# A change to a kernel

A Trainium2 kernel in raw Bass. Each change is traced through the code before it is run; then its result is given, and at the end why.

## The inputs

From the reference program:

~~~python
D_MODEL = 2048
BATCH = 1
SEQ = 256
DEPTH = 1
N_BRANCH = 4
BRANCH_WIDTH = D_MODEL // 4
LRU_WIDTH = BRANCH_WIDTH
LRU_BLOCKS = 8
LRU_BLOCK_DIM = LRU_WIDTH // LRU_BLOCKS
LRU_CONV = 4
LRU_C = 8.0
POOL_WIDTH = BRANCH_WIDTH
POOL_WINDOWS = (2, 4, 8, 16)
POOL_GROUPS = 4
POOL_GROUP_DIM = POOL_WIDTH // POOL_GROUPS
SCONV_WIDTH = BRANCH_WIDTH
SCONV_K = 3
ATTN_HEADS = 8
HEAD_DIM = BRANCH_WIDTH // ATTN_HEADS
ATTN_WIDTH = ATTN_HEADS * HEAD_DIM
Q_BLOCK = 128
D_FF = 4 * D_MODEL
EPS = 1e-6
IN_SIZES = (LRU_WIDTH, POOL_WIDTH, 3 * SCONV_WIDTH, 3 * ATTN_WIDTH, ATTN_HEADS, N_BRANCH * D_MODEL)
N_IN = sum(IN_SIZES)
HEAD_DIM_2 = 64
A_HEADS = 8
A_WIDTH = A_HEADS * HEAD_DIM_2
DILATED_PAIRS = ((128, 1), (512, 4), (2048, 16))
B_WIDTH = 512
CONV_WIDTH = 31
C_Q_HEADS = 16
C_KV_HEADS = 2
C_WIDTH = C_Q_HEADS * HEAD_DIM_2
C_WINDOW = 128
MIX_WIDTH = A_WIDTH + B_WIDTH + C_WIDTH
IN_WIDTH = sum(IN_WIDTHS)
D_FF_2 = -(-(8 * D_MODEL) // (3 * 256)) * 256
BLOCK = 128
def setup_inputs(seed=0):
    out = dict(first_inputs(seed))
    for name, value in second_inputs(seed + 1).items():
        if name != "x":
            out[name + "_2"] = value
    return out
def setup_inputs(seed=0):
    import zlib
    import numpy as np
    out = dict(_drawn_inputs(seed))
    spreads = {}
    factors = {'lru_br': 8.0,
     'lru_bi': 8.0,
     'q_norm_g': 4.522,
     'k_norm_g': 4.631,
     'norm1_g_2': 8.0,
     'a_q_g_2': 8.0,
     'a_k_g_2': 8.0,
     'conv_b_2': 26.001,
     'conv_ln_g_2': 45.395,
     'conv_ln_b_2': 43.936,
     'c_q_g_2': 8.0,
     'c_k_g_2': 8.0,
     'c_sinks_2': 129.716,
     'norm2_g_2': 6.291}
    for name, (base, spread) in spreads.items():
        noise = np.random.default_rng([zlib.crc32(name.encode()), seed]).standard_normal(out[name].shape)
        drawn = base * np.exp(spread * noise) if base else spread * noise
        out[name] = __import__('jax').numpy.asarray(drawn.astype(out[name].dtype))
    for name, factor in factors.items():
        out[name] = (out[name] * factor).astype(out[name].dtype)
    return out
~~~

## The kernel

This version passes the check below. Parts that the changes do not touch are left out, as marked.

~~~python
from contextlib import ExitStack
import numpy as np
import concourse.bass as bass
from concourse import mybir
F32 = mybir.dt.float32
F32R = mybir.dt.float32r
I32 = mybir.dt.int32
ALU = mybir.AluOpType
ACT = mybir.ActivationFunctionType
AX = mybir.AxisListType
P = 128
T = 256
MT = T // P
D = 2048
KT = D // P
NW = 512
UK = 4
UN = KT // UK
# ... lines 19 to 22 left out
CT = W // P
# ... lines 24 to 39 left out
R_CONV, R_CONVB, R_BR, R_BI, R_LAM, R_PSCALE, R_SC = 0, 4, 5, 6, 7, 8, 9
# ... lines 41 to 64 left out
def build(nc, t, out):
    ctx = ExitStack()
    with ctx:
        sem = lambda name: ctx.enter_context(nc.semaphore(name))
        base = -(-nc.sbuf_base // 32) * 32
        room = (nc.sbuf_usable_end - base) // KB - 1
        ctx.enter_context(nc.sbuf_tensor("arena", [P, room * 256], F32))
        def at(name, kb, shape, dtype=F32):
            return nc.alloc_sbuf_tensor_at(name, shape, dtype, offset=base + int(kb * KB))
        raw = at("raw", 0, [P, RAW, UK, NW])
        whi = at("whi", 32, [P, SPL, UK, NW], F32R)
        wlo = at("wlo", 48, [P, SPL, UK, NW], F32R)
        opA_hi = at("opA_hi", 64, [P, KT, T], F32R)
        opA_lo = at("opA_lo", 80, [P, KT, T], F32R)
        opB_hi = at("opB_hi", 96, [P, KT, T], F32R)
        opB_lo = at("opB_lo", 112, [P, KT, T], F32R)
        xres = at("xres", 128, [P, MT, D])
# ... lines 82 to 88 stand in the diff
        ones = at("ones", c0 + 1, [P, P])
        mask = at("mask", c0 + 1.5, [P, T])
        par = at("par", c0 + 2.5, [P, CT, NPAR])
# ... lines 92 to 97 stand in the diff
        f_heads = at("f_heads", c0 + 8.25 + 21, [P, T])
        c1 = c0 + 8.25
        used = [0]
        def small(n):
            used[0] += n
            assert used[0] <= 384
            return smalls[:, used[0] - n:used[0]]
        sumsq = small(8).rearrange("p (m c) -> p m c", m=MT)
        msq, rms, rstd = small(2), small(2), small(2)
        ftok = small(16)
        sp_neg, sp_abs, sp_e, sp_t, sp_r, sp_s, sp_s2, sp_p, logf = [small(16) for _ in range(9)]
        l_neg, l_abs, l_e, l_t, l_r, l_s, l_s2, l_p, l_c, l_c2 = [small(4) for _ in range(10)]
        recip_count = small(16 * CT).rearrange("p (g t) -> p g t", g=CT)
# ... lines 111 to 116 stand in the diff
        xaT = at("xaT", c1, [P, CT, LP + T])
        xpT = at("xpT", c1 + 4.25, [P, CT, PP + T])
        zT = at("zT", c1 + 8.75, [P, CT, SP_ + T])
        gbT = at("gbT", c1 + 13, [P, CT, T])
        lru_u = at("lru_u", c1 + 17, [P, CT, T])
# ... lines 122 to 141 left out
        tp = ctx.enter_context(nc.psum_tensor("tp", [P, 2, NW], F32))
        sd = ctx.enter_context(nc.psum_tensor("sd", [P, 2, NW], F32))
# ... lines 144 to 172 left out
        gain2 = at("gain2", c1, [P, D])
# ... lines 174 to 186 left out
        turned = sem("turned")
        op_hi = sem("op_hi")
        op_lo = sem("op_lo")
        staged = sem("staged")
        x_in = [sem(f"x_in{j}") for j in range(UN)]
# ... lines 192 to 198 stand in the diff
        rc_ready = sem("rc_ready")
        rows_in, bc_in, f_in, sw_in = sem("rows_in"), sem("bc_in"), sem("f_in"), sem("sw_in")
        par_turned, par_ready = sem("par_turned"), sem("par_ready")
        stored = sem("stored")
        side_turned = sem("side_turned")
# ... lines 204 to 217 left out
        qk_done, s_ready, max_ready, p_ready, p_turned, pT_ready, pv_done = [
            sem("at_" + n) for n in ("qk", "s", "max", "p", "turn", "pT", "pv")]
# ... lines 220 to 233 left out
        class Chain:
            def __init__(self, eng, s):
                self.eng, self.s, self.n = eng, s, 0
            def mark(self, ins):
                ins.then_inc(self.s, 1)
# ... lines 239 to 242 left out
            def done(self, ins):
                self.need(self.mark(ins))
# ... lines 245 to 260 left out
        def hi_unit(eng, group, j, cols=NW):
# ... lines 262 to 264 left out
            for half in range(HV):
                k = halves[half]
                eng.activation(whi[:, j % SPL, k, 0:cols], raw[:, j, k, 0:cols], ACT.Copy).then_inc(hi_split, 1)
        def lo_unit(eng, group, j, cols=NW):
            for half in range(HV):
                k = halves[half]
                eng.wait_ge(hi_split, group * (UN * HV) + j * HV + half + 1)
                eng.tensor_tensor(wlo[:, j % SPL, k, 0:cols], raw[:, j, k, 0:cols],
                                  whi[:, j % SPL, k, 0:cols].bitcast(F32), ALU.subtract).then_inc(lo_split, 1)
        def unit_products(eng, group, j, pair, hi, lo, kt, first, last, cols=NW, mid=None):
            s = j % SPL
            for half in range(HV):
# ... lines 277 to 281 left out
                for i in tiles:
                    for m in range(MT):
                        eng.matmul(acc[:, pair, m, 0:cols], hi[:, kt + i, m * P:(m + 1) * P], whi[:, s, i, 0:cols],
# ... lines 285 to 288 left out
                for i in tiles:
                    for m in range(MT):
                        mm = eng.matmul(acc[:, pair, m, 0:cols], hi[:, kt + i, m * P:(m + 1) * P], wlo[:, s, i, 0:cols],
# ... lines 292 to 300 left out
        def turn(eng, src, before):
            for m in range(MT):
                if not (isinstance(before, int) and before == 0):
                    eng.wait_ge(op_lo, before + m - 1)
                for c in range(CT):
                    tr = eng.transpose(tp[:, m, c * P:(c + 1) * P], src(m, c), ident[:, :])
                tr.then_inc(turned, 1)
        def turned_hi(eng, before, hi, kt):
            for m in range(MT):
                eng.wait_ge(turned, before + m + 1)
                eng.activation(hi[:, kt:kt + CT, m * P:(m + 1) * P],
                               tp[:, m].rearrange("p (c t) -> p c t", c=CT), ACT.Copy).then_inc(op_hi, 1)
        def turned_lo(eng, before, hi, lo, kt):
            for m in range(MT):
                eng.wait_ge(op_hi, before + m + 1)
                eng.tensor_tensor(lo[:, kt:kt + CT, m * P:(m + 1) * P],
                                  tp[:, m].rearrange("p (c t) -> p c t", c=CT),
                                  hi[:, kt:kt + CT, m * P:(m + 1) * P].bitcast(F32),
                                  ALU.subtract).then_inc(op_lo, 1)
        G_GATE0, G_LOOP, G_OUT, G_UP0, G_DLOOP, G_DLAST = 8, 13, 28, 32, 36, 60
        R_GATE0, R_LOOP, R_OUT, R_UP0, R_DLOOP, R_DLAST = 8, 16, 40, 44, 48, 72
        T_XN, T_YD, T_MERGED, T_XN2, T_HID, T_XN3 = 0, 8, 10, 18, 26, 58
# ... lines 323 to 348 left out
        attentions = [Attention(
            0, lambda h: qT[0:AUG, h, :], lambda h: kT[0:AUG, h, :], lambda h, kt: v_sb[:, kt, h * HD:(h + 1) * HD],
            lambda tile: tp[:, tile], (scores, probs, probsT), (negmax, rowsum, rinv), mask)]
        def windowed(a):
            return Attention(
                a, lambda h: pair_of(q2T[:, a - 1], h), lambda h: kwT[(h % 2) * HD:(h % 2 + 1) * HD, a - 1, :],
                lambda h, kt: kv_tok[:, kt, P + (a - 1) * HD:P + a * HD], lambda tile: tp[:, 0],
                (scores2, probs2, probsT2), [x[:, a - 1] for x in (negmax2, rowsum2, rinv2)], win_mask,
                (nsink[:, (a - 1) * HEADS:a * HEADS], sink_e[:, a - 1]))
        attentions += [windowed(1), windowed(2), Attention(
            3, lambda h: pair_of(q2T[:, 0], h), lambda h: pair_of(kdT, h),
            lambda h, kt: vd_sb[:, kt, h * HD:(h + 1) * HD], lambda tile: tp[:, 0],
# ... lines 361 to 379 left out
        def chunk(n, width=NW):
            return slice(n * width, (n + 1) * width) if isinstance(n, int) else bass.ds(n * width, width)
# ... lines 382 to 384 left out
        def _(sp):
            def rows_load():
                for r, name in ((R_CONV, "lru_conv_w"), (R_SC, "sconv_w"), (R_CONV2, "conv_w_2")):
                    w = t[name][0]
                    sp.dma_start(rows_par[r:r + w.shape[0], :], w).then_inc(rows_in, 16)
                for r, name in ((R_CONVB, "lru_conv_b"), (R_BR, "lru_br"), (R_BI, "lru_bi"), (R_LAM, "lru_lambda"),
                                (R_PSCALE, "pool_scale"), (R_CONV2B, "conv_b_2"), (R_LNG, "conv_ln_g_2"),
                                (R_LNB, "conv_ln_b_2")):
                    sp.dma_start(rows_par[r:r + 1, :], t[name]).then_inc(rows_in, 16)
                for r, name in ((R_AQG, "a_q_g_2"), (R_CQG, "c_q_g_2"), (R_AKG, "a_k_g_2"), (R_CKG, "c_k_g_2")):
                    sp.dma_start(rows_par[r:r + 1, :].rearrange("p (h d) -> p h d", d=HD),
                                 t[name].unsqueeze(1).to_broadcast([1, W // HD, HD])).then_inc(rows_in, 16)
            def broadcast_load():
                sp.dma_start(f_raw[:, :, :], w_in[:, :, IN_F:IN_GATE]).then_inc(f_in, 16)
                for c, name in ((B_QG, "q_norm_g"), (B_KG, "k_norm_g"), (B_FB, "forget_b"), (B_SINK, "c_sinks_2")):
                    n = t[name].shape[1]
                    sp.dma_start(bcast[:, c:c + n], t[name][0].partition_broadcast(P)).then_inc(bc_in, 16)
            def group_weights_load():
                sp.wait_ge(pads, 2)
                for dst, name in ((wr_sb, "lru_wr"), (wi_sb, "lru_wi")):
                    for b in range(2):
                        sp.dma_start(dst[b * HD:(b + 1) * HD, :, b * HD:(b + 1) * HD],
# ... lines 407 to 421 stand in the diff
            for k in range(NB):
                load_unit(sp, G_GATE0 + NB, k, w_br, CT * k, 0)
            for i in range(3):
                for k in range(NB):
                    for j in range(UN):
                        load_unit(sp, G_LOOP + k + i * 5, j, w_in, UK * j, i * NW + (IN_GATE + k * D + NW))
                for k in range(NB):
                    load_unit(sp, G_LOOP + NB + i * 5, k, w_br, CT * k, i * NW + NW)
            for n in range(UN):
                for j in range(UN):
                    load_unit(sp, G_OUT + n, j, w_out, UK * j, n * NW)
            for c in range(UN):
                for j in range(UN):
                    load_unit(sp, G_UP0 + c, j, w_up, UK * j, c * NW)
            def down_loads(g, q):
                for n in range(UN):
                    for j in range(UN):
                        load_unit(sp, g + n, j, w_dn[:, q * KT:(q + 1) * KT] if isinstance(q, int) else
                                  w_dn[:, bass.ds(q * KT, KT)], UK * j, n * NW)
            for i in range(3):
                down_loads(G_DLOOP + i * 8, i)
                for c in range(UN):
                    for j in range(UN):
                        load_unit(sp, G_DLOOP + UN + c + i * 8, j, w_up, UK * j, i * D + (D + c * NW))
            down_loads(G_DLAST, 3)
            for r, col in enumerate(HEAD2):
                for j in range(UN):
                    load_unit(sp, G_HEAD2 + r, j, w_in2, UK * j, col, head2_cols(col))
            for u, (kt, n, _, _) in enumerate(OUT2):
                load_unit(sp, G_OUT2 + u // UN, u % UN, w_out2, kt, n * NW)
            def pair_loads(g, col):
                for w in (w_gate2, w_up2):
                    for j in range(UN):
                        load_unit(sp, g, j, w, UK * j, col)
# ... lines 456 to 458 left out
            for n in range(UN):
                for k in range(CH2_FIRST):
                    u = n * CH2_FIRST + k
                    load_unit(sp, G_PAIR0 + 2 * CH2_FIRST + u // UN, u % UN, w_dn2, UK * k, n * NW)
            for i in range(2):
                for c in range(CH2_LOOP):
                    pair_loads(i * LOOP2_RUNS + (G_LOOP2 + 2 * c), i * (CH2_LOOP * NW) + (CH2_FIRST + c) * NW)
                for n in range(UN):
                    for j in range(UN):
                        rows = w_dn2[:, bass.ds(i * (CH2_LOOP * CT) + CH2_FIRST * CT, CH2_LOOP * CT)]
                        load_unit(sp, i * LOOP2_RUNS + (G_LOOP2 + 2 * CH2_LOOP + n), j, rows, UK * j, n * NW)
            for n in range(UN):
                for m in range(MT):
                    sp.wait_ge(read_dve, (READERS.count("D") - UN + n) * MT + m + 1)
                    sp.dma_start(out[0, m * P:(m + 1) * P, chunk(n)], xres[:, m, chunk(n)]).then_inc(stored, 16)
            sp.wait_ge(stored, UN * MT * 16)
        @block.gpsimd
        def _(pool):
            own = Chain(pool, pool_own)
            n0 = own.mark(pool.memset(ident[:, :], 0.0))
# ... lines 479 to 482 left out
            pool.affine_select(out=ident[:, :], in_=ident[:, :], compare_op=ALU.not_equal, fill=1.0, base=0,
# ... lines 484 to 501 left out
            for g in range(CT):
# ... lines 503 to 510 left out
                pool.tensor_tensor(xpT[:, g, PP:], dst[:, PP:], xpT[:, g, PP:], ALU.subtract).then_inc(pooled, 1)
# ... lines 512 to 529 left out
            def merge(n):
                for k in range(1, NB):
                    run = R_GATE0 + n * 2 * NB + NB + k
                    pool.wait_ge(read_dve, readers_before(run + 1, "D") * MT)
                    if k > 1:
                        pool.wait_ge(merged_ready, n * (NB - 1) + k - 1)
                    pool.tensor_tensor(xres[:, :, chunk(n)], xres[:, :, chunk(n)], stage[:, :, :],
# ... lines 537 to 539 left out
            def gained(run, n, gain=gainB):
                pool.wait_ge(read_dve, readers_before(run + 1, "D") * MT)
                for m in range(MT):
                    pool.tensor_tensor(stage[:, m, :], xres[:, m, chunk(n)], gain[:, chunk(n)],
# ... lines 544 to 581 left out
            for n in range(UN):
                if n:
                    pool.wait_ge(turned, T_XN4 + n * MT)
                gained(R_OUT2 + 2 * UN + n, n, gain2)
        @block.scalar
        def _(act):
            def evac(run, out, func=ACT.Copy, done=None, cols=NW):
                act.wait_ge(units_used, UN * (run + 1) if done is None else done)
                for m in range(MT):
                    act.activation(out(m), acc[:, run % 2, m, 0:cols], func, scale=rstd[:, m:m + 1]).then_inc(read_act, 1)
            def relu_evac(run, done):
                evac(run, lambda m: stage[:, m, :], ACT.Relu, done)
            def side_copy(n, out):
                act.wait_ge(side_turned, n + 1)
                rows = out.shape[0]
                act.activation(out, tp[0:rows, n % 2].rearrange("p (c t) -> p c t", c=CT), ACT.Copy).then_inc(side_read, 1)
            def channel_copy(n, dst, pad):
# ... lines 599 to 605 stand in the diff
                    act.activation(junk[:, m, :], xres[:, m, chunk(n)], ACT.Square,
                                   accum_out=sumsq[:, m, n:n + 1]).then_inc(sq_done, 1)
            def norm_root(norm):
                act.wait_ge(msq_done, norm + 1)
                act.activation(rms[:, :], msq[:, :], ACT.Sqrt).then_inc(rms_done, 1)
            def head_root_of(n):
# ... lines 612 to 623 left out
            def copy_probsT(a, g):
# ... lines 625 to 627 left out
                act.activation(a.probsT[:, :], sd[:, 1, :], ACT.Copy).then_inc(pT_ready, 1)
            def attention_side(a, s):
                s = s - A0[a.set]
                if 2 <= s < 2 + len(GROUPS):
                    exps(a, s - 2)
                if 4 <= s < 4 + len(GROUPS):
                    copy_probsT(a, s - 4)
                if a.sinks and s in (5, 9):
                    tile = int(s == 9)
# ... lines 637 to 648 stand in the diff
                if s == 3:
                    act.wait_ge(f_in, 16)
                    act.activation(f_hi[:, :, :], f_raw[:, :, :], ACT.Copy).then_inc(f_split, 1)
                if s == 4:
                    act.wait_ge(rstd_done, 1)
                    evac(0, lambda m: stage[:, m, :])
                    act.wait_ge(par_turned, 1)
                    act.activation(par[:, :, :], sd[:, 0, 0:CT * NPAR].rearrange("p (c r) -> p c r", c=CT),
                                   ACT.Copy).then_inc(par_ready, 1)
                if s == 5:
                    act.wait_ge(f_mm, 1)
                    act.activation(f_heads[0:HEADS, :], sd[0:HEADS, 1, 0:T], ACT.Copy).then_inc(f_rows, 1)
                if s == 6:
                    act.wait_ge(f_mm, 2)
                    for m in range(MT):
                        act.activation(ftok[:, m * HEADS:(m + 1) * HEADS], sd[:, 1, T + m * HEADS:T + (m + 1) * HEADS],
                                       ACT.Copy, scale=rstd[:, m:m + 1]).then_inc(f_tok, 1)
                    channel_copy(0, xaT, LP)
                if s == 8:
                    evac(1, lambda m: stage[:, m, :])
                    act.wait_ge(f_abs, 1)
                    act.activation(sp_e[:, :], sp_abs[:, :], ACT.Exp, scale=-1.0).then_inc(f_exp, 1)
                    act.wait_ge(lam_abs, 1)
                    act.activation(l_e[:, :], l_abs[:, :], ACT.Exp, scale=-1.0).then_inc(lam_exp, 1)
# ... lines 673 to 676 left out
                if s == 13:
                    act.wait_ge(lru_mm, 1)
                    for c in range(CT):
                        act.activation(lru_r[:, c, :], sd[:, c // 2, (c % 2) * T:(c % 2 + 1) * T], ACT.Sigmoid,
                                       bias=par[:, c, R_BR:R_BR + 1]).then_inc(r_ready, 1)
                if s == 16:
                    act.wait_ge(lru_mm, 2)
                    for c in range(CT):
                        act.activation(lru_g[:, c, :], sd[:, c // 2, (c % 2) * T:(c % 2 + 1) * T], ACT.Sigmoid,
                                       bias=par[:, c, R_BI:R_BI + 1]).then_inc(g_ready, 1)
                if s == 17:
                    act.wait_ge(z_ready, CT)
                    for c in range(CT):
                        act.activation(lru_r[:, c, :], lru_r[:, c, :], ACT.Exp, scale=l_c[:, c:c + 1]).then_inc(a_ready, 1)
# ... lines 691 to 700 left out
                if s == 25:
                    act.wait_ge(h_ready, CT)
                    act.activation(opB_hi[:, 0:CT, :], lru_u[:, :, :], ACT.Copy).then_inc(y_hi, 1)
                if s == 26:
                    head_root_of(0)
                    act.wait_ge(pool_mm, 1)
                    for c in range(CT):
                        act.activation(opB_hi[:, CT + c, :], sd[:, c // 2, (c % 2) * T:(c % 2 + 1) * T], ACT.Copy,
                                       scale=par[:, c, R_PSCALE:R_PSCALE + 1]).then_inc(y_hi, 1)
# ... lines 710 to 714 left out
                if s == 31:
                    act.wait_ge(sc_gated, 1)
                    act.activation(opB_hi[:, 2 * CT:3 * CT, :], lru_z[:, :, :], ACT.Copy).then_inc(y_hi, 1)
# ... lines 718 to 735 left out
                if s == 48:
                    evac(R_GATE0 + 3, lambda m: gates[:, 3, m, :], ACT.Sigmoid)
                    turned_hi(act, T_YD, opB_hi, 3 * CT)
# ... lines 739 to 743 left out
            def merged_hi(c):
                turned_hi(act, T_MERGED + c * MT, opA_hi, c * CT)
                act.dma_start(xres[:, :, chunk(c)],
                              t["x"][0].rearrange("(m p) d -> p m d", p=P)[:, :, chunk(c)]).then_inc(x_back[c], 16)
                if c == 0:
                    act.dma_start(gainB[:, :], t["norm_mlp_g"][0].partition_broadcast(P)).then_inc(gain_in[0], 16)
# ... lines 750 to 761 left out
            for n in range(UN):
                for j in range(UN):
# ... lines 764 to 766 left out
                    if n and j == 0:
                        act.wait_ge(read_dve, readers_before(R_OUT + n, "D") * MT)
# ... lines 769 to 771 left out
            for c in range(UN):
                for j in range(UN):
                    hi_unit(act, G_UP0 + c, j)
                    if j == 0 and c == 0:
                        act.wait_ge(read_dve, readers_before(R_UP0, "D") * MT)
# ... lines 777 to 782 left out
                    if j == 3 and c == 1:
                        act.wait_ge(staged, 4 * MT)
                        act.dma_start(gainB[:, :], t["norm1_g_2"][0].partition_broadcast(P)).then_inc(gain_in[1], 16)
# ... lines 786 to 800 left out
            for n in range(UN):
                for j in range(UN):
# ... lines 803 to 807 left out
                    if n and j == 0:
                        act.wait_ge(read_dve, readers_before(R_DLAST + n, "D") * MT)
# ... lines 810 to 814 left out
            def tp_copy(name, out, scale=1.0):
                b, n = tp_use(name)
                act.wait_ge(tp_full[b], n + 1)
                act.activation(out, tp[:, b].rearrange("p (c t) -> p c t", c=CT), ACT.Copy,
                               scale=scale).then_inc(tp_free[b], 1)
# ... lines 820 to 828 left out
            def mix_turned_hi(name, a, m):
# ... lines 830 to 832 left out
                act.activation(opA_hi[:, kt:kt + CT, m * P:(m + 1) * P], tp[:, b].rearrange("p (c t) -> p c t", c=CT),
                               ACT.Copy).then_inc(mix_hi, 1)
# ... lines 835 to 837 left out
            def side2(s):
                if s == 0:
                    act.wait_ge(read_dve, readers_before(R_HEAD2, "D") * MT)
# ... lines 841 to 861 left out
                if s == 31:
                    b, n = tp_use("n1")
                    act.wait_ge(tp_free[b], n + 1)
                    for c in range(CT):
                        act.activation(silT[:, c, :], silT[:, c, :], ACT.Silu, bias=par[:, c, R_LNB:R_LNB + 1],
                                       scale=par[:, c, R_LNG:R_LNG + 1]).then_inc(silu_done, 1)
                    act.wait_ge(silu_done, CT)
                if s == 31:
                    act.activation(opA_hi[:, K_CONV:K_CONV + CT, :], silT[:, :, :], ACT.Copy).then_inc(conf_hi, 1)
                if s == 34:
                    act.wait_ge(conf_lo, 1)
                    act.dma_start(gain2[:, :], t["norm2_g_2"][0].partition_broadcast(P)).then_inc(gain_in[2], 16)
# ... lines 874 to 880 left out
                if 10 <= s < 9 + len(TAPS_ACT):
                    for k in range(TAPS_ACT[s - 10], TAPS_ACT[s - 9]):
# ... lines 883 to 889 left out
                        for c in range(CT):
                            act.activation(tap_ring[:, e % 2, c, :], hT[:, c, k:k + T], ACT.Copy,
                                           scale=par[:, c, R_CONV2 + k:R_CONV2 + k + 1]).then_inc(tap_made, 1)
# ... lines 893 to 910 left out
                if 46 <= s <= 49:
                    n = s - 46
                    act.wait_ge(read_dve, readers_before(R_OUT2 + 2 * UN + n + 1, "D") * MT)
# ... lines 914 to 919 left out
            def gate_evac(run, done, i=0):
                act.wait_ge(read_dve, i * (2 * CH2_LOOP * MT) + readers_before(run, "D") * MT)
                evac(run, lambda m: silu_gate[:, m, :], ACT.Silu, done)
            for r in range(2 * CH2_FIRST):
                for j in range(UN):
# ... lines 925 to 931 left out
                    if r and r % 2 == 0 and j == 2:
                        turned_hi(act, T_HID2 + (r // 2 - 1) * MT, opA_hi, (r // 2 - 1) * CT)
            for u in range(CH2_FIRST * UN):
                hi_unit(act, G_PAIR0 + 2 * CH2_FIRST + u // UN, u % UN)
                if u == 2:
                    turned_hi(act, T_HID2 + (CH2_FIRST - 1) * MT, opA_hi, (CH2_FIRST - 1) * CT)
            for i in range(2):
                for r in range(LOOP2_RUNS):
                    for j in range(UN):
# ... lines 941 to 944 left out
                        if r % 2 == 0 and 1 <= c <= CH2_LOOP and j == 2:
                            before = T_HID2 + (CH2_FIRST + c - 1) * MT
                            turned_hi(act, i * (CH2_LOOP * MT) + before, opA_hi, (c - 1) * CT)
        @block.tensor
        def _(pe):
            def products(group, run, j, hi, lo, kt, mid=None):
                if j == 0:
                    pair_free(pe, run)
                unit_products(pe, group, j, run % 2, hi, lo, kt, j == 0, j == UN - 1, mid=mid)
            def stage_operand(c, before, staged_by):
                pe.wait_ge(staged, staged_by)
                turn(pe, lambda m, b: stage[:, m, b * P:(b + 1) * P], before)
            def side_turn(n, blocks):
                if n < 2:
                    pe.wait_ge(op_lo, T_YD)
                else:
                    pe.wait_ge(side_read, n - 1)
                for c, b in enumerate(blocks):
                    w = b.shape[1]
                    tr = pe.transpose(tp[0:w, n % 2, c * P:(c + 1) * P], b, ident[:, :])
# ... lines 965 to 971 left out
            def lru_products(w):
                for c in range(CT):
                    mm = pe.matmul(sd[:, c // 2, (c % 2) * T:(c % 2 + 1) * T], w[:, c, :], lru_u[:, c, :],
                                   start=True, stop=True)
                mm.then_inc(lru_mm, 1)
            def qk(a, g):
# ... lines 978 to 981 left out
                for i, h in enumerate(heads):
                    mm = pe.matmul(sd[:, 0, i * width:(i + 1) * width], a.q(h)[:, tile * P:(tile + 1) * P],
                                   a.k(h)[:, 0:width], start=True, stop=True)
                mm.then_inc(qk_done, 1)
            def turn_probs(a, g):
# ... lines 987 to 989 left out
                for b in range(CT):
                    tr = pe.transpose(sd[:, 1, b * P:(b + 1) * P], a.probs[:, g % 2, b * P:(b + 1) * P], ident[:, :])
# ... lines 992 to 1005 left out
                    pv_wait(s - 4)
                    pv(a, s - 4)
            def attention_mid(a, s):
                if 3 <= s - A0[a.set] < 3 + len(GROUPS):
                    turn_probs(a, s - A0[a.set] - 3)
# ... lines 1011 to 1016 stand in the diff
                    tr.then_inc(par_turned, 1)
                if s == 3:
                    pe.wait_ge(f_split, 2)
                    for kt in range(KT):
                        o = sd[0:HEADS, 1, 0:T]
                        pe.matmul(o, f_hi[:, kt, :], opA_hi[:, kt, :], start=kt == 0, stop=False)
                        pe.matmul(o, f_lo[:, kt, :], opA_hi[:, kt, :], start=False, stop=False)
                        mm = pe.matmul(o, f_hi[:, kt, :], opA_lo[:, kt, :], start=False, stop=kt == KT - 1)
                    mm.then_inc(f_mm, 1)
                if s == 4:
                    pe.wait_ge(f_rows, 1)
                    for m in range(MT):
                        tr = pe.transpose(sd[:, 1, T + m * HEADS:T + (m + 1) * HEADS], f_heads[0:HEADS, m * P:(m + 1) * P],
                                          ident[0:HEADS, 0:HEADS])
# ... lines 1031 to 1036 left out
                if s == 9:
                    pe.wait_ge(f_log, 1)
                    pe.matmul(sd[:, 1, 0:HEADS], tri[:, :], logf[:, 0:HEADS], start=True, stop=True)
                    pe.matmul(sd[:, 1, HEADS:2 * HEADS], tri[:, :], logf[:, HEADS:2 * HEADS], start=True, stop=False)
                    pe.matmul(sd[:, 1, HEADS:2 * HEADS], ones[:, :], logf[:, 0:HEADS],
# ... lines 1042 to 1056 left out
                if s == 24:
                    pe.wait_ge(pooled, CT)
                    pe.wait_ge(g_ready, CT)
                    for c in range(CT):
                        mm = pe.matmul(sd[:, c // 2, (c % 2) * T:(c % 2 + 1) * T], pw_sb[:, c, :],
# ... lines 1062 to 1068 left out
                    aug_turn(12 + 2 * (s - 33), k_aug, s - 33)
                attention_side(attentions[0], s,
                               lambda tile: pe.wait_ge(side_read, 14 + 2 * tile),
                               lambda g: pe.wait_ge(side_read, 16))
                if s == 47:
                    pe.wait_ge(o_ready, MT)
# ... lines 1075 to 1082 stand in the diff
                if s < UN - 1:
# ... lines 1084 to 1089 stand in the diff
                        xn_ready(j)
                    products(r, r, j, opA_hi, opA_lo, UK * j, lambda: mid(r * UN + j))
                    side(r * UN + j)
            for k in range(NB):
                if k == 0:
                    pe.wait_ge(y_lo, 6)
                if k == NB - 1:
                    pe.wait_ge(op_lo, T_MERGED)
                pair_free(pe, R_GATE0 + NB + k)
                unit_products(pe, G_GATE0 + NB, k, k % 2, opB_hi, opB_lo, CT * k, True, True)
            def merged_turn(c):
                pe.wait_ge(merged_ready, (NB - 1) * (c + 1))
                turn(pe, lambda m, b: xres[:, m, c * NW + b * P:c * NW + (b + 1) * P], T_MERGED + c * MT)
            def gate_turn(i, last=False):
                for k in range(NB):
                    for j in range(UN):
                        if j == 0:
                            pair_free(pe, R_LOOP + k, i, NB, NB)
                        unit_products(pe, G_LOOP + k + i * 5, j, k % 2, opA_hi, opA_lo, UK * j, j == 0, j == UN - 1)
# ... lines 1109 to 1116 left out
            for n in range(UN):
                for j in range(UN):
                    if n == 0:
                        xn_ready(j, T_MERGED)
                    products(G_OUT + n, R_OUT + n, j, opA_hi, opA_lo, UK * j)
# ... lines 1122 to 1135 left out
            for i in range(3):
                for r in range(2 * UN):
                    down = r < UN
                    for j in range(UN):
                        if j == 0:
                            pair_free(pe, R_DLOOP + r, i, UN, UN)
                        if r == 0:
                            pe.wait_ge(op_lo, i * (UN * MT) + T_HID + (j + 1) * MT)
                        unit_products(pe, i * (2 * UN) + G_DLOOP + r, j, r % 2, opA_hi if down else opB_hi,
                                      opA_lo if down else opB_lo, UK * j, j == 0, j == UN - 1)
# ... lines 1146 to 1150 left out
            for n in range(UN):
                for j in range(UN):
                    if n == 0:
                        xn_ready(j, T_HID + 12 * MT)
                    products(G_DLAST + n, R_DLAST + n, j, opA_hi, opA_lo, UK * j)
# ... lines 1156 to 1159 left out
            def tp_turn(name, blocks):
# ... lines 1161 to 1163 left out
                for c, x in enumerate(blocks):
                    tr = pe.transpose(tp[:, b, c * P:(c + 1) * P], x, ident[:, :])
# ... lines 1166 to 1228 left out
            for u, (kt, n, first, last) in enumerate(OUT2):
# ... lines 1230 to 1236 left out
                unit_products(pe, G_OUT2 + u // UN, u % UN, run % 2, opA_hi, opA_lo, kt, first, last,
                              mid=lambda: mid2(8 * UN + u))
                side2(8 * UN + u)
            def hidden_turn(before, run, i=0):
                pe.wait_ge(read_dve, i * (2 * CH2_LOOP * MT) + readers_before(run + 1, "D") * MT)
                turn(pe, lambda m, b: stage[:, m, b * P:(b + 1) * P], before)
# ... lines 1243 to 1251 left out
            for n in range(UN):
                for k in range(CH2_FIRST):
# ... lines 1254 to 1258 left out
                    unit_products(pe, G_PAIR0 + 2 * CH2_FIRST + u // UN, u % UN, n % 2, opA_hi, opA_lo, UK * k,
# ... lines 1260 to 1262 left out
            for i in range(2):
                for r in range(LOOP2_RUNS):
# ... lines 1265 to 1267 left out
                    for j in range(UN):
                        if j == 0:
                            pair_free(pe, R_LOOP2 + r, i, CH2_LOOP, 2 * CH2_LOOP)
                        if r == 2 * CH2_LOOP:
                            pe.wait_ge(op_lo, i * (CH2_LOOP * MT) + before + (j + 1) * MT)
                        unit_products(pe, i * LOOP2_RUNS + (G_LOOP2 + r), j, r % 2, opB_hi if pairs else opA_hi,
                                      opB_lo if pairs else opA_lo, UK * j, j == 0, j == UN - 1)
                        if r % 2 == 0 and 1 <= c <= CH2_LOOP and j == 0:
                            hidden_turn(i * (CH2_LOOP * MT) + before + (c - 1) * MT, R_LOOP2 + r - 1, i)
# ... lines 1277 to 1286 stand in the diff
                dve.tensor_scalar(msq[:, :], msq[:, :], 1.0 / D, EPS, ALU.mult, ALU.add).then_inc(msq_done, 1)
            def inverse_rms(norm):
                dve.wait_ge(rms_done, norm + 1)
                dve.reciprocal(rstd[:, :], rms[:, :]).then_inc(rstd_done, 1)
            def soft(z, neg, mag, done):
                own.done(dve.tensor_scalar(neg, z, -1.0, None, ALU.mult))
# ... lines 1293 to 1305 left out
            def taps(out, src, row, k0, k1, taps_n, ready=None):
                for k in range(k0, k1):
                    for c in range(CT):
                        w = par[:, c, row + k:row + k + 1]
                        x = src[:, c, k:k + T]
                        if k == 0:
                            b = par[:, c, R_CONVB:R_CONVB + 1] if row == R_CONV else 0.0
                            ins = dve.tensor_scalar(out[:, c, :], x, w, b, ALU.mult, ALU.add)
                        else:
                            own.need(tap_marks[c])
                            ins = dve.scalar_tensor_tensor(out[:, c, :], x, w, out[:, c, :], ALU.mult, ALU.add)
                        if k == taps_n - 1:
                            ins.then_inc(ready, 1)
                        else:
                            tap_marks[c] = own.mark(ins)
# ... lines 1321 to 1326 left out
            def head_scale(n, aug, gain):
                dve.wait_ge(head_root, n + 1)
                own.done(dve.reciprocal(hinv[:, :], hroot[:, :]))
                dve.tensor_tensor(aug[:, :, 0:HD], stage[:, :, :].rearrange("p m (h d) -> p (m h) d", d=HD),
                                  hinv[:, :].unsqueeze(2).to_broadcast([P, MT * HEADS, HD]), ALU.mult).then_inc(head_scaled, 1)
                dve.wait_ge(head_scaled, n + 1)
                dve.tensor_tensor(aug[:, :, 0:HD], aug[:, :, 0:HD],
                                  bcast[:, gain:gain + HD].unsqueeze(1).to_broadcast([P, MT * HEADS, HD]),
                                  ALU.mult).then_inc(aug_done, 1)
            def score_step(a, g):
# ... lines 1337 to 1342 left out
                dve.tensor_tensor(s_view, sd[:, 0, :].rearrange("p (h k) -> p h k", k=width),
                                  a.mask[:, T - width:T].unsqueeze(1).to_broadcast([P, n, width]), ALU.add).then_inc(s_ready, 1)
# ... lines 1345 to 1351 left out
            def normalise(a, tile):
# ... lines 1353 to 1358 left out
                r = a.rinv[:, cols].rearrange("p (b a) -> p b a", b=2).unsqueeze(3).to_broadcast([P, 2, HEADS // 2, HD])
# ... lines 1360 to 1364 left out
            def attention_side(a, s):
                s = s - A0[a.set]
                if a.sinks and s in (4, 8):
# ... lines 1368 to 1370 left out
                    dve.tensor_tensor(a.sinks[1][:, cols], a.negmax[:, cols], a.sinks[0], ALU.subtract).then_inc(sink_arg, 1)
# ... lines 1372 to 1375 left out
            def side(s):
                if s == 3:
                    dve.wait_ge(f_split, 1)
                    dve.tensor_tensor(f_lo[:, :, :], f_raw[:, :, :], f_hi[:, :, :].bitcast(F32), ALU.subtract).then_inc(f_split, 1)
# ... lines 1380 to 1387 left out
                if s == 6:
                    dve.wait_ge(f_tok, 2)
                    z = ftok.rearrange("p (m h) -> p m h", m=MT)
                    own.done(dve.tensor_tensor(z, z, bcast[:, B_FB:B_FB + HEADS].unsqueeze(1).to_broadcast([P, MT, HEADS]), ALU.add))
# ... lines 1392 to 1413 left out
                if s == 11:
                    dve.wait_ge(cum_mm, 1)
                    dve.wait_ge(pads, 8)
                    cum = sd[:, 1, 0:MT * HEADS]
                    dve.tensor_copy(q_aug[:, :, HD:HD + 1], cum.unsqueeze(2)).then_inc(f_cum, 2)
                    dve.tensor_scalar(k_aug[:, :, HD + 1:AUG], cum.unsqueeze(2), -1.0, None, ALU.mult).then_inc(f_cum, 2)
# ... lines 1420 to 1454 left out
                if s == 26:
                    taps(lru_z, zT, R_SC, 2, 3, SC_TAPS, sc_ready)
                    dve.wait_ge(y_hi, 1)
                    dve.tensor_tensor(opB_lo[:, 0:CT, :], lru_u[:, :, :], opB_hi[:, 0:CT, :].bitcast(F32),
                                      ALU.subtract).then_inc(y_lo, 1)
                if s == 27:
                    head_scale(0, q_aug, B_QG)
                if s == 28:
                    dve.wait_ge(y_hi, 1 + CT)
                    for c in range(CT):
                        dve.scalar_tensor_tensor(opB_lo[:, CT + c, :], sd[:, c // 2, (c % 2) * T:(c % 2 + 1) * T],
                                                 par[:, c, R_PSCALE:R_PSCALE + 1],
                                                 opB_hi[:, CT + c, :].bitcast(F32), ALU.mult, ALU.subtract).then_inc(y_lo, 1)
# ... lines 1468 to 1471 left out
                if s == 32:
                    dve.wait_ge(y_hi, 2 + CT)
                    dve.tensor_tensor(opB_lo[:, 2 * CT:3 * CT, :], lru_z[:, :, :], opB_hi[:, 2 * CT:3 * CT, :].bitcast(F32),
                                      ALU.subtract).then_inc(y_lo, 1)
                attention_side(attentions[0], s)
                if s == 48:
                    turned_lo(dve, T_YD, opB_hi, opB_lo, 3 * CT)
            def branch_part(n, k, run, done, i=0):
                dve.wait_ge(units_used, done)
                gates_before = (readers_before(R_GATE0, "A") + k + 1) * MT
                dve.wait_ge(read_act, i * (NB * MT) + gates_before)
                if k:
                    before = k - 1 if k > 1 else 0
                    if k > 1 or not isinstance(i, int) or i:
                        dve.wait_ge(merged_ready, i * (NB - 1) + before)
# ... lines 1487 to 1501 stand in the diff
            for g in range(1, G_GATE0 + NB):
                for j in range(UN):
                    attention_first(attentions[0], g * UN + j)
                    lo_unit(dve, g, j)
                    side(g * UN + j)
# ... lines 1507 to 1512 left out
            def merged_lo(c):
                turned_lo(dve, T_MERGED + c * MT, opA_hi, opA_lo, c * CT)
# ... lines 1515 to 1527 left out
            def add_to_x(run, n, done):
                dve.wait_ge(units_used, done)
                for m in range(MT):
                    dve.tensor_tensor(xres[:, m, chunk(n)], acc[:, run % 2, m, :], xres[:, m, chunk(n)],
                                      ALU.add).then_inc(read_dve, 1)
            for n in range(UN):
                for j in range(UN):
# ... lines 1535 to 1542 left out
                    if n and j == 2:
                        turned_lo(dve, T_XN2 + (n - 1) * MT, opB_hi, opB_lo, (n - 1) * CT)
            for c in range(UN):
                for j in range(UN):
# ... lines 1547 to 1552 left out
                    if j == 2 and c == 0:
                        turned_lo(dve, T_XN2 + 3 * MT, opB_hi, opB_lo, 3 * CT)
                    if j == 2 and c:
                        turned_lo(dve, T_HID + (c - 1) * MT, opA_hi, opA_lo, (c - 1) * CT)
            for i in range(3):
                for r in range(2 * UN):
                    for j in range(UN):
                        lo_unit(dve, i * (2 * UN) + (G_DLOOP + r), j)
                        up = UN - 1 if r == 0 else r - UN - 1
                        if j == 2 and up >= 0:
                            before = T_HID + (up if r == 0 else UN + up) * MT
                            turned_lo(dve, i * (UN * MT) + before, opA_hi, opA_lo, up * CT)
                        if j == 0 and 1 <= r <= UN:
                            add_to_x(R_DLOOP + r - 1, r - 1, i * (8 * UN) + (G_DLOOP + r) * UN)
            for n in range(UN):
                for j in range(UN):
                    lo_unit(dve, G_DLAST + n, j)
                    if n == 0 and j == 2:
                        turned_lo(dve, T_HID + 15 * MT, opA_hi, opA_lo, 3 * CT)
                    if n and j == 0:
                        add_to_x(R_DLAST + n - 1, n - 1, (G_DLAST + n) * UN)
                    if n and j == 2:
                        turned_lo(dve, T_XN3 + (n - 1) * MT, opB_hi, opB_lo, (n - 1) * CT)
            conv_marks = [0] * CT
            def conv_taps(k0, k1):
                for k in range(k0, k1):
                    for c in range(CT):
                        w, x = par[:, c, R_CONV2 + k:R_CONV2 + k + 1], hT[:, c, k:k + T]
                        if k == 0:
                            ins = dve.tensor_scalar(yT[:, c, :], x, w, par[:, c, R_CONV2B:R_CONV2B + 1], ALU.mult, ALU.add)
                        else:
                            own.need(conv_marks[c])
                            ins = dve.scalar_tensor_tensor(yT[:, c, :], x, w, yT[:, c, :], ALU.mult, ALU.add)
                        conv_marks[c] = own.mark(ins)
# ... lines 1587 to 1605 left out
            def mix_turned_lo(name, a, m):
# ... lines 1607 to 1609 left out
                dve.tensor_tensor(opA_lo[:, kt:kt + CT, tokens], tp[:, b].rearrange("p (c t) -> p c t", c=CT),
                                  opA_hi[:, kt:kt + CT, tokens].bitcast(F32), ALU.subtract).then_inc(tp_free[b], 1)
            def side2(s):
# ... lines 1613 to 1662 left out
                if s == 26:
# ... lines 1664 to 1669 left out
                    dve.tensor_scalar(bn_var[:, :].unsqueeze(2), bn2[:, :, 1:2], EPS, None, ALU.add).then_inc(ln_var, 1)
                if s == 28:
                    dve.wait_ge(ln_root, 1)
                    own.done(dve.reciprocal(bn_inv[:, :], bn_root[:, :]))
                    for m in range(MT):
                        dve.tensor_scalar(y_tok[:, m, :], y_tok[:, m, :], bn2[:, m, 0:1], bn_inv[:, m:m + 1],
                                          ALU.subtract, ALU.mult).then_inc(ln_done, 1)
                if s == 31:
                    dve.wait_ge(conf_hi, 1)
                    dve.tensor_tensor(opA_lo[:, K_CONV:K_CONV + CT, :], silT[:, :, :],
                                      opA_hi[:, K_CONV:K_CONV + CT, :].bitcast(F32), ALU.subtract).then_inc(conf_lo, 1)
# ... lines 1681 to 1757 left out
~~~

## The check

Each version is built for the chip and then run in the instruction-level simulator with its race detector on. The run must end, and the outputs must be finite and agree with the reference within bounds. A version can fail by a data race, a semaphore race, a deadlock, NaN or inf, wrong values, a read of memory that it has not written, or a refusal by the build. The simulator fills memory that was never written with NaN and refuses most reads of bytes that still belong to an earlier tile.

## Change 1, to the kernel above

~~~diff
--- before.py
+++ after.py
@@ -82,7 +82,6 @@
         stage = at("stage", 144, [P, MT, NW])
         gainB = at("gainB", 148, [P, D])
         gates = at("gates", 156, [P, NB, MT, NW])
-        x_gained = at("x_gained", 96, [P, MT, D])
         c0 = 172
         ident = at("ident", c0, [P, P])
         tri = at("tri", c0 + 0.5, [P, P])
@@ -92,6 +91,7 @@
         bcast = at("bcast", c0 + 3.5, [P, NBC])
         f_raw = at("f_raw", c0 + 5, [P, KT, HEADS])
         steps = at("steps", c0 + 8, [P, 16], I32)
+        gain_col = at("gain_col", c0 + 8.125, [P, KT])
         f_hi = at("f_hi", c0 + 5.5, [P, KT, HEADS], F32R)
         f_lo = at("f_lo", c0 + 6, [P, KT, HEADS], F32R)
         smalls = at("smalls", c0 + 6.5, [P, 384])
@@ -111,6 +111,7 @@
         negmax, rowsum, rinv = small(16), small(16), small(16)
         hsum, hroot, hinv = small(16), small(16), small(16)
         rows_par = at("rows_par", 156, [P, W])
+        gain_rows = at("gain_rows", 158, [P, P])
         junk = at("junk", 160, [P, MT, NW])
         pool_a = at("pool_a", c1, [P, PP + T])
         pool_b = at("pool_b", c1 + 1.25, [P, PP + T])
@@ -192,7 +193,7 @@
         x_back = [sem(f"x_back{j}") for j in range(UN)]
         gain_in = [sem(f"gain_in{n}") for n in range(1, 4)]
         sq_done = sem("sq_done")
-        xg_done = sem("xg_done")
+        gain_landed, gain_turned, gain_ready = sem("gain_landed"), sem("gain_turned"), sem("gain_ready")
         msq_done, rms_done, rstd_done = sem("msq_done"), sem("rms_done"), sem("rstd_done")
         dve_own, pool_own = sem("dve_own"), sem("pool_own")
         consts, pads = sem("consts"), sem("pads")
@@ -407,15 +408,15 @@
                                      t[name][0, b::2].rearrange("h i j -> i h j")).then_inc(sw_in, 16)
                 sp.dma_start(pw_sb[:, :, :], t["pool_w"][0].rearrange("g i j -> i g j")).then_inc(sw_in, 16)
             for j in range(UN):
-                sp.dma_start(gainB[:, chunk(j)], t["norm_mix_g"][0, chunk(j)].partition_broadcast(P)).then_inc(x_in[j], 16)
                 sp.dma_start(xres[:, :, chunk(j)],
                              t["x"][0].rearrange("(m p) d -> p m d", p=P)[:, :, chunk(j)]).then_inc(x_in[j], 16)
                 load_unit(sp, 0, j, w_in, UK * j, HEAD1[0])
-                if j < 3:
-                    (rows_load, broadcast_load, group_weights_load)[j]()
+            rows_load()
             for r, col in enumerate(HEAD1[1:]):
                 for j in range(UN):
                     load_unit(sp, r + 1, j, w_in, UK * j, col)
+                    if r == 0 and j < 2:
+                        (broadcast_load, group_weights_load)[j]()
             for k in range(NB):
                 for j in range(UN):
                     load_unit(sp, G_GATE0 + k, j, w_in, UK * j, IN_GATE + k * D)
@@ -599,7 +600,7 @@
                 for m in range(MT):
                     side_copy(n + m, dst[:, :, pad + m * P:pad + (m + 1) * P])
             def norm_squares(norm, n):
-                act.wait_ge(x_in[n], 32)
+                act.wait_ge(x_in[n], 16)
                 if norm or n:
                     act.wait_ge(sq_done, (norm * UN + n) * MT)
                 for m in range(MT):
@@ -637,12 +638,24 @@
                     act.wait_ge(sink_arg, sink_step(a.set, tile))
                     e = a.sinks[1][:, tile * HEADS:(tile + 1) * HEADS]
                     act.activation(e, e, ACT.Exp).then_inc(sink_exp, 1)
+            def first_hi(j):
+                act.wait_ge(turned, T_XN + (j + 1) * MT)
+                for c in range(CT):
+                    k = j * CT + c
+                    ins = act.activation(opA_hi[:, k, :].rearrange("p (m t) -> p m t", m=MT), tp[:, :, c * P:(c + 1) * P],
+                                         ACT.Copy, scale=gain_col[:, k:k + 1])
+                    if c % 2:
+                        ins.then_inc(op_hi, 1)
+            act.dma_start(gain_rows[0:KT, :], t["norm_mix_g"][0].rearrange("(k p) -> k p", p=P)).then_inc(gain_landed, 16)
+            act.wait_ge(gain_turned, 1)
+            act.activation(gain_col[:, :], sd[:, 0, 0:KT], ACT.Copy).then_inc(gain_ready, 1)
+            act.wait_ge(gain_ready, 1)
             for j in range(UN):
                 if j == 0:
-                    turned_hi(act, T_XN, opA_hi, 0)
+                    first_hi(0)
                 hi_unit(act, 0, j)
                 if j:
-                    turned_hi(act, T_XN + j * MT, opA_hi, j * CT)
+                    first_hi(j)
                 norm_squares(0, j)
             norm_root(0)
             def side(s):
@@ -1011,6 +1024,7 @@
             def side(s):
                 if s == 2:
                     pe.wait_ge(rows_in, 15 * 16)
+                    pe.wait_ge(gain_ready, 1)
                     for c in range(CT):
                         tr = pe.transpose(sd[:, 0, c * NPAR:(c + 1) * NPAR], rows_par[0:NPAR, c * P:(c + 1) * P],
                                           ident[0:NPAR, 0:NPAR])
@@ -1075,8 +1089,10 @@
                     turn(pe, lambda m, c: stage[:, m, c * P:(c + 1) * P], T_YD)
             pe.wait_ge(consts, 4)
             def xn_turn(j):
-                pe.wait_ge(xg_done, j + 1)
-                turn(pe, lambda m, c: x_gained[:, m, j * NW + c * P:j * NW + (c + 1) * P], T_XN + j * MT)
+                pe.wait_ge(x_in[j], 16)
+                if j:
+                    pe.wait_ge(op_lo, T_XN + j * MT)
+                turn(pe, lambda m, c: xres[:, m, j * NW + c * P:j * NW + (c + 1) * P], T_XN + j * MT)
             def xn_ready(j, before=T_XN):
                 pe.wait_ge(op_lo, before + (j + 1) * MT)
             def mid(s):
@@ -1084,6 +1100,8 @@
                     xn_turn(s + 1)
                 attention_mid(attentions[0], s)
             xn_turn(0)
+            pe.wait_ge(gain_landed, 16)
+            pe.transpose(sd[:, 0, 0:KT], gain_rows[0:KT, :], ident[0:KT, 0:KT]).then_inc(gain_turned, 1)
             for r in range(12):
                 for j in range(UN):
                     if r == 0:
@@ -1277,10 +1295,16 @@
         @block.vector
         def _(dve):
             own = Chain(dve, dve_own)
-            def first_gained(j):
-                dve.wait_ge(x_in[j], 32)
-                dve.tensor_tensor(x_gained[:, :, chunk(j)], xres[:, :, chunk(j)],
-                                  gainB[:, chunk(j)].unsqueeze(1).to_broadcast([P, MT, NW]), ALU.mult).then_inc(xg_done, 1)
+            def first_lo(j):
+                dve.wait_ge(op_hi, T_XN + (j + 1) * MT)
+                for c in range(CT):
+                    k = j * CT + c
+                    hi = opA_hi[:, k, :].bitcast(F32).rearrange("p (m t) -> p m t", m=MT)
+                    ins = dve.scalar_tensor_tensor(opA_lo[:, k, :].rearrange("p (m t) -> p m t", m=MT),
+                                                   tp[:, :, c * P:(c + 1) * P], gain_col[:, k:k + 1], hi,
+                                                   ALU.mult, ALU.subtract)
+                    if c % 2:
+                        ins.then_inc(op_lo, 1)
             def mean_square(norm):
                 dve.wait_ge(sq_done, (norm + 1) * UN * MT)
                 own.done(dve.tensor_reduce(msq[:, :], sumsq[:, :, :], AX.X, ALU.add))
@@ -1487,15 +1511,13 @@
                 for m in range(MT):
                     dve.tensor_tensor(stage[:, m, :] if k else xres[:, m, chunk(n)], acc[:, run % 2, m, :],
                                       gates[:, k, m, :], ALU.mult).then_inc(read_dve, 1)
-            first_gained(0)
+            dve.wait_ge(gain_ready, 1)
             for j in range(UN):
                 if j == 0:
-                    turned_lo(dve, T_XN, opA_hi, opA_lo, 0)
+                    first_lo(0)
                 lo_unit(dve, 0, j)
                 if j:
-                    turned_lo(dve, T_XN + j * MT, opA_hi, opA_lo, j * CT)
-                if j < UN - 1:
-                    first_gained(j + 1)
+                    first_lo(j)
             mean_square(0)
             inverse_rms(0)
             side(3)
~~~

### Trace

1. Hunks in order.
   - Buffers: `x_gained` (96 KB, over `opB_hi`) goes; `gain_col` [P,16] comes at `c0 + 8.125`, `gain_rows` [P,128] at 158.
   - Semaphores: `xg_done` goes; `gain_landed`, `gain_turned`, `gain_ready` come.
   - SP: the `gainB` load of `norm_mix_g` goes, so `x_in[j]` gets one 16. `rows_load` moves after the four x loads, the other two loads into group 1.
   - ACT: `norm_squares` waits for 16; `first_hi` and the gain setup replace `turned_hi`.
   - PE: side 2 waits on `gain_ready`; `xn_turn` turns `xres`; a transpose of `gain_rows` goes into `sd[:, 0, 0:16]`.
   - DVE: `first_lo` replaces `first_gained` and `turned_lo`.

2. Space. `steps` is 16 int32, 64 bytes, ending at c0+8.0625. `gain_col` covers c0+8.125 to c0+8.1875, below `c1 = c0 + 8.25`. `rows_par` is 2 KB, 156 to 158; `gain_rows` is 512 bytes, 158 to 158.5; `junk` starts at 160. `gates` (156 to 172) lies over `gain_rows`. Could a gate write come before the gain is read? ACT writes the gates by `evac`, long after its own `act.wait_ge(gain_turned, 1)`, which follows the only read. No overlap in time among the printed names.

3. Who writes the gain before its reads? ACT issues `gain_rows[0:KT, :]`, 16 rows of 128, with +16 on `gain_landed`. PE waits `gain_landed >= 16`, then transposes [16,128] with `ident[0:KT, 0:KT]` into [128,16]; `consts >= 4` stands before it. ACT waits `gain_turned >= 1` and copies to all 16 columns on 128 partitions. ACT's own later scale read follows `act.wait_ge(gain_ready, 1)`, which matters because ACT's FIFO alone does not make a small result visible to the next instruction. DVE has `dve.wait_ge(gain_ready, 1)` first. Each reader has a wait.

4. Index of the gain. `gain_col[p,k]` holds gain[128k+p]. Turn j, block c reads columns `j * NW + c * P`, so partition p of `tp[:, m, c*P:...]` is feature 512j+128c+p, and `k = j * CT + c` gives 128k = 512j+128c. For j=3, c=3, k is 15, the last column. Values agree.

5. Bank `sd[:, 0]`. PE writes it for the gain, ACT reads it, then PE writes it for `par` at s=2. The added `pe.wait_ge(gain_ready, 1)` orders that write after ACT's read. At s=3 PE uses `sd[:, 1]`. The printed `attention_mid` starts only at 3 steps past `A0`, and its work needs q and k made much later. No two engines meet in the bank.

6. `tp` banks, by hand. Each `first_hi` and `first_lo` instruction touches both banks, [P,2,128].
   - j=0: PE raises `turned` to 2; ACT waits for 2, runs c=0..3, raising `op_hi` at c=1 and c=3 to 2. DVE waits `op_hi >= 2`, so it reads only after all four ACT reads; it raises `op_lo` to 2.
   - j=1: would `turn`'s `before + m - 1` = 1 let PE overwrite bank 0 while DVE still reads blocks 2 and 3? The new `pe.wait_ge(op_lo, T_XN + j * MT)` asks for 2 first, which shuts this.
   - j=3: PE waits for 6; then `turned`, `op_hi`, `op_lo` end at 8, equal to `T_YD`.
   
   The next user, `side_turn`, waits `op_lo >= T_YD` for n<2.

7. The blocks c=0 and c=2 carry no increment. Does the count cover them? The PSUM page of the Trainium skill says ScalarE and VectorE queues are strict FIFO and that engine-attached updates fire on completion. FIFO alone speaks of issue; the VectorE page adds that the next op, if it is held, does not start until the pipe empties, but warns that this is no visibility fence for a same-engine read. Here the readers are other engines. For DVE, the kernel's `own.need(tap_marks[c])` waits on one particular mark while three others of the same semaphore may be in flight, which is sound only if completions come in order. For ACT the printed lines give less direct support. This remains a small doubt.

8. `xres` is now read by PE. It is written by SP's load, and `pe.wait_ge(x_in[j], 16)` covers the single +16. Later DVE overwrites it in `branch_part` at k=0. DVE has by then passed `op_hi >= 8`, itself behind `turned >= 8`, and `mean_square` waits for all squares. The removed `dve.wait_ge(x_in[j], 32)` leaves no DVE reader bare. The removed `xg_done` wait protected only `x_gained`. `norm_squares` asks 16, now the whole total.

9. Operands. `ACT.Copy` with a [P,1] SBUF scale stands already in `f_tok`. `scalar_tensor_tensor` has one PSUM tensor, one SBUF tensor and an SBUF pointer, as the pool-scale code has. Both PSUM views start at partition 0 and are 4-byte. Advanced Engine Details allows reading several PSUM banks in one instruction. The result is x·g minus its rounded hi part, the same split as before up to where the product is rounded.

10. Can the new order hang? PE issues turn 0 before waiting on `gain_landed`; ACT issues that DMA before its first wait. DVE waits `gain_ready`, then `op_hi`. ACT at j=1 does `hi_unit(0,1)` then waits `turned >= 4`, which PE gives in `mid(0)` after `op_lo >= 2`. DVE runs `lo_unit(0,0)` before `first_lo(1)`, so unit 0 can finish in either order of `mid` and the lo products. No cycle.

11. Moved loads. `raw` is 32 KB in 8 KB units, so four slots; `load_unit(1, 0)` presumably waits for unit 0 (its body is left out). PE side 2 needs 15 row DMAs: 3+8+4, all issued before any group 1 load. `f_in`, needed at ACT side 3, follows only `load_unit(1, 0)`, and unit 0 needs no f data. `pads >= 2` previously blocked SP earlier than now. These queues drain.

12. Weighing. Nothing certain was found. The riskiest new access is PE rewriting both `tp` banks at j≥1, because both halves are now read per block; `pe.wait_ge(op_lo, T_XN + j * MT)` closes it. The unincremented blocks and hidden uses of removed names are the residual risks. The forecast is a pass.

Verdict before the run: it passes the check (chance of passing: 90 in 100).

### Result

The version passed the check. It also gave the right result on a Trainium2 chip.

## Why change 1 passed

A near version failed with a data race:

~~~text
PsumBankConflict: PSUM bank conflict (core 0): DVE READ(tp) and the earlier Activation READ(tp) both use PSUM bank 4, partitions 0-31, and nothing orders them: the earlier instruction is Activation instruction #6 and engine DVE is only synchronized with Activation instructions through #4.
Prior Instruction I-1304 : ACT Activation out=[dt.float32r@opA_hi_52_set+768:[[4096, 128], [1, 256]]] in=[dt.float32@tp_set+384:[[1024, 128], [512, 2], [1, 128]], 0, dt.float32@gain_col_68_set+3:[[16, 128], [1, 1]], 0] func=ActivationFunctionType.Copy  update:S[op_hi]++1
[cut]
~~~

From that version to this one:

~~~diff
--- before.py
+++ after.py
@@ -1297,8 +1297,7 @@
             own = Chain(dve, dve_own)
             def first_lo(j):
+                dve.wait_ge(op_hi, T_XN + (j + 1) * MT)
                 for c in range(CT):
                     k = j * CT + c
-                    if c % 2 == 0:
-                        dve.wait_ge(op_hi, T_XN + j * MT + c // 2 + 1)
                     hi = opA_hi[:, k, :].bitcast(F32).rearrange("p (m t) -> p m t", m=MT)
                     ins = dve.scalar_tensor_tensor(opA_lo[:, k, :].rearrange("p (m t) -> p m t", m=MT),
~~~

In the old code `turned_hi` and `turned_lo` split `tp` by token half `m`, one PSUM bank per instruction. The new `first_hi` and `first_lo` use `tp[:, :, c * P:(c + 1) * P]`, so every instruction reads both banks. A different block `c` is therefore no protection. The rule, from the PSUM page and the message, is that two engines may not access one bank and 32-partition quadrant at the same time, reads against reads included.

The line that keeps it right is `dve.wait_ge(op_hi, T_XN + (j + 1) * MT)`. For j=0 it asks for 2, reached after ACT's c=3, its last read of that turn.

The near version waited for `T_XN + j * MT + c // 2 + 1`, which is 1 at c=0; c=1 had no wait of its own, and c=2 waited for 2. The message's ACT instruction has `tp_set+384` and `gain_col_68_set+3`, so it is j=0, c=3. DVE was synchronized only through ACT #4, which by the instruction order is c=1. The cut message does not name the DVE read; it is c=0 or c=1, since the wait for 2 at c=2 would have covered ACT #6.

On the other side, `pe.wait_ge(op_lo, T_XN + j * MT)` keeps PE from rewriting the banks before DVE has finished.

The trace in hindsight. The forecast was right. Step 6 decided it: with j=0 it put DVE's reads after all four ACT reads by `op_hi >= 2`, which is exactly the ordering the near version lost. Step 12 ranked the PE rewrite as riskiest, while the near version broke at the ACT and DVE reads; step 6 had closed both.



Step 7's doubt over blocks without an increment is settled for the checker: the version passes with c=0 and c=2 unincremented. The chip gave the right result in its run. Step 11 rested on a guess ("presumably") about the body of `load_unit`, which is left out, and on the unseen increments of `pads`.

To carry over. When a PSUM split between ScalarE and VectorE changes from one bank per instruction to column blocks spanning both banks, check that the second engine waits for the first engine's last read of those banks, since reading disjoint columns does not prevent a conflict.
